# A change to a kernel

A Trainium2 kernel in raw Bass. Each change is traced through the code before it is run; then its result is given, and at the end why.

## The inputs

From the reference program:

~~~python
D_MODEL = 1024
BATCH = 1
SEQ = 2048
DEPTH = 1
DEC_BATCH = 1
DEC_SEQ = 32
PAST_LEN = 512
CHUNK = 64
WINDOW = 128
BAND_CHUNKS = WINDOW // CHUNK
CACHE_WIN = min(WINDOW, PAST_LEN)
HEAD_DIM = 64
N_Q_HEADS = 8
N_KV_HEADS = 2
GQA_GROUP = N_Q_HEADS // N_KV_HEADS
ATT_WIDTH = N_Q_HEADS * HEAD_DIM
KV_WIDTH = N_KV_HEADS * HEAD_DIM
ATT_SCALE = HEAD_DIM ** -0.5
RWKV_HEADS = 8
RWKV_HEAD = 64
RWKV_WIDTH = RWKV_HEADS * RWKV_HEAD
DECAY_LORA = 64
AAA_LORA = 64
GATE_LORA = 128
SHIFT_WIDTH = 3 * RWKV_WIDTH + DECAY_LORA + AAA_LORA + GATE_LORA
SHIFT_SPLITS = (RWKV_WIDTH, 2 * RWKV_WIDTH, 3 * RWKV_WIDTH,
                3 * RWKV_WIDTH + DECAY_LORA, 3 * RWKV_WIDTH + DECAY_LORA + AAA_LORA)
N_BRANCH = 2
GATE_WIDTH = N_BRANCH * D_MODEL
OFF_K = ATT_WIDTH
OFF_V = OFF_K + KV_WIDTH
OFF_RW = OFF_V + KV_WIDTH
OFF_GATE = OFF_RW + SHIFT_WIDTH
IN_WIDTH = OFF_GATE + GATE_WIDTH
D_FF = ((8 * D_MODEL + 3 * 256 - 1) // (3 * 256)) * 256
RMS_EPS = 1e-6
def setup_inputs(seed: int = 0) -> dict:
    key = jax.random.key(seed)
    ks = jax.random.split(key, 32)
    f32 = jnp.float32
    L = DEPTH
    nrm = lambda k, shape, scale: jax.random.normal(k, shape, f32) * scale
    return {
        'x_prompt': nrm(ks[0], (BATCH, SEQ, D_MODEL), 1.0),
        'x_sample': nrm(ks[1], (DEC_BATCH, DEC_SEQ, D_MODEL), 1.0),
        'cache_attn_k': nrm(ks[2], (L, DEC_BATCH, CACHE_WIN, N_KV_HEADS, HEAD_DIM), 1.0),
        'cache_attn_v': nrm(ks[3], (L, DEC_BATCH, CACHE_WIN, N_KV_HEADS, HEAD_DIM), 1.0),
        'state_rwkv': nrm(ks[4], (L, DEC_BATCH, RWKV_HEADS, RWKV_HEAD, RWKV_HEAD), 0.5),
        'state_shift': nrm(ks[5], (L, DEC_BATCH, 1, SHIFT_WIDTH), 1.0),
        'norm1_g': 1.0 + nrm(ks[6], (L, D_MODEL), 0.1),
        'w_in': nrm(ks[7], (L, D_MODEL, IN_WIDTH), D_MODEL ** -0.5),
        'attn_sinks': nrm(ks[8], (L, N_Q_HEADS), 1.0),
        'mu_shift': jax.random.uniform(ks[9], (L, SHIFT_WIDTH), f32),
        'w0': -1.0 + nrm(ks[10], (L, RWKV_WIDTH), 0.5),
        'w2': nrm(ks[11], (L, DECAY_LORA, RWKV_WIDTH), 0.5 * DECAY_LORA ** -0.5),
        'a0': nrm(ks[12], (L, RWKV_WIDTH), 0.1),
        'a2': nrm(ks[13], (L, AAA_LORA, RWKV_WIDTH), 0.5 * AAA_LORA ** -0.5),
        'g2': nrm(ks[14], (L, GATE_LORA, RWKV_WIDTH), GATE_LORA ** -0.5),
        'k_k': 1.0 + nrm(ks[15], (L, RWKV_WIDTH), 0.1),
        'k_a': 1.0 + nrm(ks[16], (L, RWKV_WIDTH), 0.1),
        'r_k': nrm(ks[17], (L, RWKV_HEADS, RWKV_HEAD), 0.1),
        'lnx_g': 1.0 + nrm(ks[18], (L, RWKV_WIDTH), 0.1),
        'lnx_b': nrm(ks[19], (L, RWKV_WIDTH), 0.02),
        'w_branch': nrm(ks[20], (L, N_BRANCH, ATT_WIDTH, D_MODEL), ATT_WIDTH ** -0.5),
        'w_out': nrm(ks[21], (L, D_MODEL, D_MODEL), D_MODEL ** -0.5),
        'norm2_g': 1.0 + nrm(ks[22], (L, D_MODEL), 0.1),
        'w_ffn_gate': nrm(ks[23], (L, D_MODEL, D_FF), D_MODEL ** -0.5),
        'w_ffn_up': nrm(ks[24], (L, D_MODEL, D_FF), D_MODEL ** -0.5),
        'w_ffn_down': nrm(ks[25], (L, D_FF, D_MODEL), D_FF ** -0.5),
        'final_norm_g': 1.0 + nrm(ks[26], (D_MODEL,), 0.1),
    }
def setup_inputs(seed=0):
    import zlib
    import numpy as np
    out = dict(_drawn_inputs(seed))
    spreads = {}
    factors = {'attn_sinks': 8.0, 'lnx_b': 8.0}
    for name, (base, spread) in spreads.items():
        noise = np.random.default_rng([zlib.crc32(name.encode()), seed]).standard_normal(out[name].shape)
        drawn = base * np.exp(spread * noise) if base else spread * noise
        out[name] = __import__('jax').numpy.asarray(drawn.astype(out[name].dtype))
    for name, factor in factors.items():
        out[name] = (out[name] * factor).astype(out[name].dtype)
    return out
~~~

## The kernel

This version passes the check below. Parts that the changes do not touch are left out, as marked.

~~~python
import itertools
from contextlib import ExitStack
import concourse.bass as bass
from concourse import mybir
F32 = mybir.dt.float32
F32R = mybir.dt.float32r
ALU = mybir.AluOpType
ACT = mybir.ActivationFunctionType
AX = mybir.AxisListType.X
D = 1024
CH = 64
NSAMP = 32
KD = D // 128
DFF = 2816
NFF = DFF // 128
GROUPS = (2, 4, 4, 4, 4, 4)
# ... lines 17 to 20 left out
NB = 4
# ... lines 22 to 28 left out
U_GA = NPL
U_BR = U_GA + KD
U_WO = U_BR + 2 * KD
# ... lines 32 to 45 left out
    return MT if b == NB - 1 else BT
def tokens(b):
    own = [(slice(0, BT), slice(CH + b * BT, CH + b * BT + BT))]
    return own + [(slice(BT, MT), slice(0, NSAMP))] if b == NB - 1 else own
def down_order(g, first):
    per = KD // g
    if not first:
        return [(d, k) for d in range(per) for k in range(g)]
    if g == 2:
        return [(0, 0), (1, 0), (2, 0), (0, 1), (1, 1), (2, 1), (3, 0), (3, 1)]
    return [(0, 0), (0, 1), (0, 2), (1, 0), (1, 1), (1, 2), (0, 3), (1, 3)]
def group_unit(s):
    return U_FF + sum(2 * g + KD for g in GROUPS[:s])
# ... lines 59 to 64 stand in the diff
        self.q = []
        self.h, self.cols = (2, HT) if width(b) > BT else (1, BT)
        self.half, self.spread = 0, self.h
    @property
    def last(self):
        return self.q[-1]
class Plan:
    def __init__(self):
        self.quanta, self.tiles, self.units, self.start, self.by = [], [], [], {}, {}
        self.slot, self.again, self.kept = [], [], {}
        for b in range(NB):
            self.begin("A", b)
            alone = NPL - 2 if b == 1 else NPL
            if b == 0:
                self.columns(("A", 0, 0, 0), ("A", 0, 1, 1))
            for i in range(2 if b == 0 else 0, alone):
                self.column("A", b, i, i)
            if alone < NPL:
                self.columns(("A", b, NPL - 2, NPL - 2), ("A", b, NPL - 1, NPL - 1))
            for g in GATES[b]:
                self.begin("G", g)
                at = [("G", g, i, U_GA + i if i < KD else U_BR + 2 * (i - KD)) for i in range(2 * KD)]
                self.columns(*at[:2])
                for c in at[2:-2]:
                    self.column(*c)
                self.columns(*at[-2:])
# ... lines 91 to 97 stand in the diff
            self.columns(("W", b, 0, U_WO), ("W", b, 1, U_WO + 1))
            for i in range(2, KD):
                self.column("W", b, i, U_WO + i)
        self.begin("late", 0)
# ... lines 102 to 114 stand in the diff
            self.piece[2 * (n // KD) + p // 4].append(n)
    def begin(self, stage, b):
        self.start[stage, b] = len(self.quanta)
    def tile(self, stage, b, i):
        t = Tile(stage, b, i, len(self.tiles))
        self.tiles.append(t)
        self.by[stage, b, i] = t
        return t
    def unit(self, source, parts):
        key = tuple(source)
        self.again.append(key in self.kept)
        if parts[0][0].stage in KEPT and key not in self.kept:
            self.kept[key] = len(self.kept)
        self.slot.append(self.kept.get(key))
        self.units.append(source)
        for t, p, k in parts:
            t.q.append(len(self.quanta))
            self.quanta.append((t, p, k))
    def column(self, stage, b, i, n):
        t = self.tile(stage, b, i)
        self.unit([(n, KD, 0)], [(t, k, k) for k in range(KD)])
    def columns(self, one, two):
        (a, na), (z, nz) = ((self.tile(*which), n) for *which, n in (one, two))
        for half in (0, 4):
            parts = [(t, p + k, half + k) for k in range(4) for t, p in ((a, 0), (z, 4))]
            self.unit([(na, 4, half), (nz, 4, half)], parts)
    def ffn(self, b, open_end):
        self.begin("F", b)
        for s, g in enumerate(GROUPS):
            for j in range(g):
                at = [(what, b, sum(GROUPS[:s]) + j, group_unit(s) + 2 * j + i) for i, what in enumerate(("Fg", "Fu"))]
                if s == j == 0:
                    self.columns(*at)
# ... lines 148 to 157 stand in the diff
        stage = "Fd" if half is None else f"Fd{half}"
        per = KD // g
        for first in range(0, KD, per):
            tiles = [self.tile(stage, b, s * KD + first + d) for d in range(per)]
            if half is not None:
                for t in tiles:
                    t.h, t.half = 1, half
            source = [(group_unit(s) + 2 * g + first + d, g, 0) for d in range(per)]
            self.unit(source, [(tiles[d], g * d + k, k) for d, k in down_order(g, first == 0)])
    def split(self, h):
        return 2 * self.fresh.index(h // 2) + h % 2
    def is_kept(self, h):
        return h >= 0 and not self.again[h // 2] and self.slot[h // 2] is not None
# ... lines 171 to 178 left out
def steps(engine, first, sample, final):
# ... lines 180 to 184 left out
    if engine == "V":
        s = ["ce1", "ce2"] * first + by("mx") + ["mx2"] + by("sub") + ["msk"] * (first or sample) + ["sk"]
        s += ["ksl", "n1", "zp"] + ["lwm"] * sample + ["scan", "sum", "den", "rec", "pn", "kt1", "kt2"] + ["ktm"] * sample
# ... lines 188 to 204 left out
    if engine == "A":
        s = ["ksq", "vt", "ksh", "z0", "z1", "z2", "z3", "a0", "a1", "a2", "a3", "ex", "es", "n2", "n3", "pm", "p", "ip"]
# ... lines 207 to 217 left out
class Pair:
    def __init__(self, g, b, before):
        self.g, self.b = g, b
        self.sample, self.first = g == NB * NPAIR, g == 0
# ... lines 222 to 228 left out
        self.base = {e: before.all(e) if before else 0 for e in ENGINES}
        self.before = before
# ... lines 231 to 248 left out
def pairs_of(plan):
    pairs = []
    for g in range(NB * NPAIR + 1):
        pairs.append(Pair(g, min(g // NPAIR, NB - 1), pairs[-1] if pairs else None))
    for b in range(NB):
# ... lines 254 to 258 left out
        for p, after in zip(own, own[1:] + [None]):
# ... lines 260 to 265 left out
        total = sum(w for w, _ in slots)
# ... lines 267 to 278 left out
def run(*streams):
    heads = []
    for i, s in enumerate(streams):
        for tag in s:
            heads.append([tag, i, s])
            break
    while heads:
        head = min(heads, key=lambda x: x[0:2])
# ... lines 287 to 298 left out
def hybrid_layer(nc, x, w, col, mats, loras, kv_cache, st_in, shift_in,
                 y, st_s, st_p, shift_s, shift_p, kv_s, kv_p):
    plan = Plan()
# ... lines 302 to 306 left out
    with ExitStack() as ctx:
# ... lines 308 to 402 left out
        dense = sem("dense_quanta")
# ... lines 404 to 425 left out
        def tile(stage, b, i):
            return plan.by[stage, b, i]
        def freed(t):
            e, n = plan.freed[t.n]
            return evac[e], n
        def bank(t):
            return plan.banks[t.n]
# ... lines 433 to 436 left out
        def sums(b, one):
            return PS[:, 6:8, 0:HT] if b == NB - 1 else PS[:, one, 0:BT]
        def view(ap, b):
            return ap.rearrange("p (h n) -> p h n", h=2) if b == NB - 1 else ap
        def loads(b):
            return 16 * sum(len(tokens(i)) for i in range(b + 1))
# ... lines 443 to 446 left out
        for h in range(2 * len(plan.units)):
            if plan.again[h // 2]:
                piece_loads[h] = 32 * (1 + sum(1 for g in piece_loads if g % 4 == h % 4))
            elif plan.is_kept(h):
                piece_stores[h] = 32 * (1 + sum(1 for g in piece_stores if g % 4 == h % 4))
# ... lines 452 to 462 left out
        SUMS = [("X", 1), ("N", 0), ("F", 0), ("N", 1), ("F", 1), ("N", 2), ("F", 2), ("F0", 3), ("F1", 3)]
        raw_out = [e1, acc]
        ring = [t[:] for t in (e1, acc, accn)] + [xin[:, 4 + i, :] for i in range(4)]
        def share(what, b):
            return slice(HT * int(what[1]), HT * int(what[1]) + HT) if what[1:] else slice(0, width(b))
        def final(what, b, k):
            return tile("Fd" + what[1:], b, (len(GROUPS) - 1) * KD + k)
# ... lines 470 to 492 left out
        def n2_tag(m, k, part):
            what, b = SUMS[m]
            if what == "X":
# ... lines 496 to 500 left out
            if what == "N":
# ... lines 502 to 507 left out
            if part in ("sq", "add"):
                return final(what, b, k).last + {"sq": 2.2, "add": 3.5}[part]
            end = final(what, b, KD - 1).last
            return end + {"ms": 4.9, "ln": 6.2, "ex": 7.4, "t": 10.0 + 3 * k}[part]
        @block.sync
        def _(sp):
# ... lines 514 to 533 left out
            def kept_again():
                for h in piece_loads:
# ... lines 536 to 538 left out
                    sp.wait_ge(dense, plan.piece[h - 4][-1] + 1)
# ... lines 540 to 544 left out
            def x_in():
                for b in range(1, NB):
                    for k in range(KD):
                        yield n2_tag(0, k, "ld") if b == 1 else n1_tag(b, k, "ld")
                        if k == 0 and b > 1:
                            sp.wait_ge(dense, Q["B", b - 1])
# ... lines 551 to 553 left out
            def x_res():
                for b in range(NB):
                    for k in range(KD):
# ... lines 557 to 559 left out
                        elif b < NB - 1:
                            yield n2_tag(mf(b - 1), k, "t") + 16.0
                            sp.wait_ge(y_st[k], 16 * b)
                        else:
                            yield Q["W", b] + 0.4 + 0.8 * k
                            if k == 0:
                                sp.wait_ge(dense, Q["W", b])
                        for own, there in tokens(b):
                            sp.dma_start(xres[b][:, k, own], x[:, k, there]).then_inc(xres_ld[k], 16)
            def gates_out():
                for b in range(NB):
                    for i in range(2 * KD):
                        t = tile("G", b, i)
                        yield t.last + 2.3
                        sp.wait_ge(*freed(t))
                        sp.dma_start(scr[b % 2][:, i, 0:width(b)], gst[:, i % 4, 0:width(b)]).then_inc(g_st[i % KD], 16)
            def gates_in():
                for b in range(NB):
                    T = width(b)
                    for d, k in itertools.product(range(KD), range(2)):
                        if d < 2:
                            yield Q["B", b] + 0.1 + 0.2 * d + 0.1 * k
                            if d == k == 0:
                                p = last_pair(b)
                                for s, e in ((V2, "V2"), (A2, "A2"), (G2, "G2"), (T2, "T2")):
# ... lines 585 to 591 stand in the diff
                        sp.dma_start(buf[:, k, 0:T], scr[b % 2][:, k * KD + d, 0:T]).then_inc(g_ld[d % 2][k], 16)
            def y_out():
                for b in range(NB - 1):
                    for k in range(KD):
                        yield n2_tag(mf(b), k, "t") + 1.0
                        sp.wait_ge(y_done, b * KD + k + 1)
                        for own, there in tokens(b):
                            sp.dma_start(y[:, k, there], xres[b][:, k, own]).then_inc(y_st[k], 16)
                first = CH + (NB - 1) * BT
                for f, cols in enumerate((((0, HT, first),), ((HT, BT, first + HT), (BT, MT, 0)))):
                    for k in range(KD):
                        yield n2_tag(len(SUMS) - 2 + f, k, "t") + 1.0
                        sp.wait_ge(y_done, (NB - 1 + f) * KD + k + 1)
                        for a, z, there in cols:
                            sp.dma_start(y[:, k, there:there + z - a], xlast[:, k, a:z]).then_inc(y_st[k], 16)
            def small():
# ... lines 608 to 625 left out
                sp.wait_ge(*freed(t))
# ... lines 627 to 643 left out
            sp.wait_ge(s_out, 16 * 6)
            for k in range(KD):
                sp.wait_ge(y_st[k], 16 * (NB - 1 + 3))
        @block.tensor
        def _(pe):
            def product():
                for n, (t, p, k) in enumerate(plan.quanta):
                    yield float(n)
                    piece, first = 2 * (n // KD) + p // 4, n == t.q[0]
                    if n == plan.piece[piece][0]:
                        if plan.again[piece // 2]:
                            pe.wait_ge(kept_ld[piece % 4], piece_loads[piece])
                        else:
# ... lines 657 to 667 stand in the diff
                        if t.stage == "A" and b == 0 and t.i < NRAW:
                            mv = (mh[0], ml[0])
                            if t.i == 0:
                                pe.wait_ge(raw_lo, k + 1)
                        elif t.stage == ("G" if b == 1 else "A") and t.i == (NRAW if b == 0 else 0):
                            pe.wait_ge(h_lo, KD * N1[b] + k + 1)
                    elif t.stage in ("Fg", "Fu"):
                        mv = (hh[b], hl[b])
                        if t.stage == "Fg" and t.i == 0:
                            pe.wait_ge(h_lo, KD * N2[b] + k + 1)
                    elif t.stage == "Ba":
                        mv = (ath, atl)
                        if t.i == 0 and first:
                            pe.wait_ge(V, last_pair(b).at("V", "atl"))
                    elif t.stage == "Br":
                        mv = (rwh, rwl)
                        if t.i == 0 and first:
                            pe.wait_ge(A2, last_pair(b).all("A2"))
                            pe.wait_ge(G2, last_pair(b).all("G2"))
                    elif t.stage == "W":
                        mv = (mh[b], ml[b])
                        if t.i == 0:
                            pe.wait_ge(m_lo, KD * b + k + 1)
# ... lines 691 to 696 stand in the diff
                    i = piece % 4
                    for a, (wt, mov) in enumerate(((wh[i], mv[0]), (wh[i], mv[1]), (wl[i], mv[0]))):
                        for f in range(t.h):
                            mm = pe.matmul(PS[:, bank(t) + f, 0:t.cols], wt[:, cols], mov[:, m, (t.half + f) * t.cols:(t.half + f + 1) * t.cols],
                                           start=(first and a == 0), stop=(n == t.last and a == 2))
                    mm.then_inc(dense, 1)
            def norm_sum(b, s, one):
                if b < NB - 1:
                    return pe.matmul(PS[:, one, 0:BT], mat[:, M_ONE], s[:, 0:BT], start=True, stop=True)
                for f in range(2):
                    mm = pe.matmul(PS[:, 6 + f, 0:HT], mat[:, M_ONE], s[:, f * HT:f * HT + HT], start=True, stop=True)
                return mm
            def norms1():
# ... lines 710 to 718 left out
            def norms2():
                for m, (what, b) in enumerate(SUMS):
# ... lines 721 to 723 left out
                    if what[0] == "F" and b >= NB - 2:
                        pe.wait_ge(n1_rs, 2 * len(USES))
                    if what[1:]:
                        pe.matmul(PS[:, 6 + int(what[1]), 0:HT], mat[:, M_ONE], accn[:, share(what, b)],
# ... lines 728 to 733 left out
            def tiles(c, src, dst, bank_, col_, lhs, rhs, j, w_=CH):
# ... lines 735 to 749 left out
            def fronts():
                for pr in pairs:
                    yield from front(pr)
            def tails():
                for pr in pairs:
                    yield from tail(pr)
            def front(pr):
                step = Order(pr, "T")
                W, n, b, prev = pr.w, pr.n, pr.b, pr.before
                def flat(t):
                    return t[:].rearrange("p a w -> p (a w)")[:, 0:4 * W]
                def xsl(plane, r=slice(0, 128), a=0, z=None):
                    return rw[r, plane, pr.c0 + a:pr.c0 + (W if z is None else z)]
# ... lines 763 to 767 left out
                pe.wait_ge(*freed(tile("A", b, NRW + 5)))
                if b == NB - 1:
                    pe.wait_ge(*freed(tile("G", b, 2 * KD - 1)))
# ... lines 771 to 782 left out
                def low_rank(bank_, r, m, plane, j):
                    return pe.matmul(PS[:, bank_, W * j:W * j + W], lora[r, m, 128 * j:128 * j + 128],
                                     xsl(plane, r), start=True, stop=True)
# ... lines 786 to 820 left out
                for j in range(4):
                    for c in pr.chs:
                        mm = tiles(c, own, home, 3 + c, 0, lambda r, j, par: ra[r, j * n + c, 1, :],
# ... lines 824 to 849 left out
                for j in range(4):
                    for c in pr.chs:
                        tiles(c, home, own, 5 + 2 * c, 0, of(yd[c]), of(xe[c]), j)
                for j in range(4):
                    for c in pr.chs:
                        mm = tiles(c, home, own, 5 + 2 * c, 256, of(xe[c]), of(yd[c]), j)
# ... lines 856 to 868 left out
                for j in range(4):
                    for c in pr.chs:
                        tiles(c, own, home, 4 + 2 * c, 0, part(xy[c], 1), part(xy[c], 0), j)
                for j in range(4):
                    for c in pr.chs:
                        tiles(c, own, home, 4 + 2 * c, 256, part(xy[c], 0), part(xy[c], 1), j)
                for j in range(4):
                    for c in pr.chs:
                        mm = tiles(c, own, home, 5 + 2 * c, 0, part(xy[c], 0), of(pts[c][0]), j)
# ... lines 878 to 884 left out
                for j in range(4):
                    for c in pr.chs:
                        tiles(c, home, own, 4 + 2 * c, 0, part(xy4[c], 1), part(xy4[c], 0), j)
                for j in range(4):
                    for c in pr.chs:
                        mm = tiles(c, home, own, 5 + 2 * c, 0, part(xy4[c], 0), of(pts[c][1]), j)
# ... lines 891 to 897 left out
                for j in range(4):
                    for c in pr.chs:
                        mm = tiles(c, own, home, 4 + 2 * c, 0, of(xd[c]), of(pts[c][2]), j)
# ... lines 901 to 903 left out
                for j in range(4):
                    for c in pr.chs:
                        mm = tiles(c, own, away, 3 + 2 * c, 0, lambda r, j, par: xsl(8 + j, r, CH * c, CH * c + CH),
# ... lines 907 to 913 left out
                for j in range(4):
                    for c in pr.chs:
                        mm = tiles(c, home, own, 4 + 2 * c, 0, of(pts[c][3]), lambda r, j, par: mat[r, M_ID, r], j)
# ... lines 917 to 924 left out
                for j in range(4):
                    for c in pr.chs:
                        mm = tiles(c, away, own, 4 + 2 * c, 0, lambda r, j, par: lm[c][r, par, j, CH:128],
# ... lines 928 to 931 left out
                for j in range(4):
                    for c in pr.chs:
                        tiles(c, own, home, 5 + 2 * c, 0, of(yd[c]), of(yo[c]), j)
                for j in range(4):
                    for c in pr.chs:
                        mm = tiles(c, own, home, 5 + 2 * c, 256, of(yo[c]), of(yd[c]), j)
# ... lines 938 to 944 left out
                for j in range(4):
                    for c in pr.chs:
                        tiles(c, home, own, 4 + 2 * c, 0, part(xy[c], 0), part(xy[c], 1), j)
                for j in range(4):
                    for c in pr.chs:
                        mm = tiles(c, home, own, 5 + 2 * c, 0, part(xy[c], 1), of(pts[c][3]), j)
# ... lines 951 to 962 left out
                elif prev:
# ... lines 964 to 966 left out
                for j in range(4):
                    first = tiles(0, own, home, 7, 0, lambda r, j, par: ra[r, j * n, 1, :], of(st), j, CV)
                    mm = tiles(0, own, away, 5, 0, lambda r, j, par: st[r, j, 0:CH], lambda r, j, par: ra[r, j * n, 0, :], j)
# ... lines 970 to 973 left out
                for j in range(4):
                    for c in pr.chs:
                        mm = tiles(c, own, home, 4 + 2 * c, 0, of(xd[c]), of(pts[c][4]), j)
# ... lines 977 to 986 left out
            def tail(pr):
                step = Order(pr, "T2")
                W, n, prev = pr.w, pr.n, pr.before
# ... lines 990 to 992 left out
                for c in pr.chs:
                    if c:
                        yield pr.t("Q1")
                        pe.wait_ge(V2, pr.at("V2", "oO0"))
                        for j in range(4):
                            first = tiles(c, own, home, b1_, 0, lambda r, j, par: ra[r, j * n + c, 1, :], of(st), j, CV)
                            mm = tiles(c, own, away, b0_, 0, lambda r, j, par: st[r, j, 0:CH], lambda r, j, par: ra[r, j * n + c, 0, :], j)
# ... lines 1000 to 1006 left out
                    for j in range(4):
                        mm = tiles(c, home, home, b1_, 0, of(pts[c][5]), of(rhs_[c]), j, CV)
# ... lines 1009 to 1032 left out
        def _(act):
# ... lines 1034 to 1042 left out
            def rounding():
                for h in (2 * u + i for u in plan.fresh for i in range(2)):
# ... lines 1045 to 1047 left out
                    if h >= 4:
                        act.wait_ge(dense, plan.piece[h - 4][-1] + 1)
# ... lines 1050 to 1053 left out
            def shifted():
                for b in range(NB):
                    for i in range(NRW):
                        t = tile("A", b, i)
                        yield max(t.last + 1.05, 20.5 + 1.4 * i) if b == 0 and i < NRAW else t.last + 1.05
                        act.wait_ge(dense, t.last + 1)
# ... lines 1060 to 1073 left out
                    act.wait_ge(*freed(tile("A", b, NRW - 1)))
# ... lines 1075 to 1079 left out
            def gate_tanh():
                for b in range(NB):
                    for i in range(2 * KD):
                        t = tile("G", b, i)
                        yield t.last + 1.05
                        act.wait_ge(dense, t.last + 1)
                        if i >= 4:
                            act.wait_ge(g_st[(i - 4) % KD], 32 * b + 16 * ((i - 4) // KD + 1))
                        elif b == 1:
# ... lines 1089 to 1091 left out
            def merged():
                for b in range(NB):
                    T = width(b)
                    for d in range(KD):
                        yield tile("Br", b, d).last + 3.2
                        act.wait_ge(m_sum, b * KD + d + 1)
                        act.activation(mh[b][:, d, 0:T], acc[:, 0:T], ACT.Copy).then_inc(m_hi, 1)
            def ffn():
                for b in range(NB):
                    T = width(b)
                    for j in range(NFF):
                        t = tile("Fg", b, j)
                        yield t.last + (2.2 if b == NB - 1 else 1.05)
                        act.wait_ge(dense, t.last + 1)
                        if j:
                            act.wait_ge(f_acc, b * NFF + j)
                        if j == 0:
                            act.wait_ge(h_lo, KD * (N2[b] + 1))
                        tanh_table()
                        if b == NB - 1:
                            act.wait_ge(f_s, j + 1)
                            act.activation(e2[:, 0:T], e1[:, 0:T], ACT.Tanh, scale=0.5).then_inc(f_t, 1)
                        else:
                            act.activation(view(e1[:, 0:T], b), psv(t), ACT.Tanh, scale=0.5).then_inc(f_t, 1)
                        yield tile("Fu", b, j).last + (3.4 if b == NB - 1 else 2.3)
                        act.wait_ge(f_acc, b * NFF + j + 1)
                        if j == 0:
# ... lines 1119 to 1124 stand in the diff
            def raw_first():
                for k in range(KD):
                    yield n1_tag(0, k, "rawhi")
                    act.wait_ge(xin_ld[k], loads(0))
                    act.activation(mh[0][:, k, :], xin[:, k, 0:BT], ACT.Copy, scale=cst[:, C_N1 + k:C_N1 + k + 1]).then_inc(raw_hi, 1)
            def norm1():
                for u, b in enumerate(USES):
                    bb = min(b, NB - 1)
                    T = width(bb)
                    for k in range(KD):
                        if b == NB:
                            yield n1_tag(b, k, "rawhi")
                            act.wait_ge(*freed(tile("W", bb, k)))
                            act.wait_ge(dense, free_h(True, b, k))
# ... lines 1139 to 1144 left out
                        else:
                            src = xlast[:, k, 0:T]
                            act.wait_ge(*freed(tile("W", bb, k)))
# ... lines 1148 to 1165 left out
                    for k in range(KD) if b < NB else ():
                        yield n1_tag(b, k, "hi")
                        act.wait_ge(h_t, KD * N1[b] + k + 1)
                        if b:
                            act.wait_ge(dense, free_h(True, b, k))
                        act.activation(hh[bb][:, k, 0:T], nt[k % 2][:, 0:T], ACT.Copy).then_inc(h_hi, 1)
            def norm2(which):
                sq = [acc, e1]
                for m in which:
                    what, b = SUMS[m]
                    own = share(what, b)
                    for k in range(KD):
                        yield n2_tag(m, k, "sq")
                        if what == "X":
                            act.wait_ge(xin_ld[k], loads(b))
                            if k == 0:
                                act.wait_ge(*freed(tile("A", 0, NRAW - 1)))
                        else:
                            act.wait_ge(*freed(tile("W", b, k) if what == "N" else final(what, b, k)))
                        if k == 0 and what == "N" and b == 0:
                            act.wait_ge(h_lo, KD * (N1[1] + 1))
                        if k == 0 and what[0] == "F":
                            act.wait_ge(h_lo, KD * (N2[b] + 1))
                        if k == 1 and what[0] == "F":
                            act.wait_ge(f_lo, NFF * (b + 1))
                        if k == 1 and what == "N":
# ... lines 1192 to 1198 left out
                    if what == "F":
                        act.wait_ge(h_t, KD * (N2[b] + 1))
                    done = sum(KD for w_, _ in SUMS[:m] if w_ == "F")
                    sum_ = PS[:, 6 + int(what[1]), 0:HT] if what[1:] else PS[:, 7, 0:BT]
# ... lines 1203 to 1209 left out
                    for k in range(KD) if what[0] != "F" else ():
                        yield n2_tag(m, k, "hi")
                        act.wait_ge(h_t, KD * (N1 if what == "X" else N2)[b] + k + 1)
                        act.wait_ge(dense, free_h(what == "X", b, k))
                        act.activation(hh[b][:, k, own], ring[k % 7][:, own], ACT.Copy).then_inc(h_hi, 1)
            def fronts():
                for pr in pairs:
                    yield from front(pr)
            def tails():
                for pr in pairs:
                    yield from tail(pr)
            def front(pr):
# ... lines 1222 to 1289 left out
                if pr.before:
                    act.wait_ge(G2, pr.before.all("G2"))
# ... lines 1292 to 1343 left out
        def _(pool):
# ... lines 1345 to 1356 left out
            def fronts():
                for pr in pairs:
                    yield from front(pr)
            def tails():
                for pr in pairs:
                    yield from tail(pr)
            def front(pr):
# ... lines 1364 to 1402 left out
                if pr.before:
                    pool.wait_ge(V2, pr.before.at("V2", "ob"))
# ... lines 1405 to 1418 left out
        def _(dve):
# ... lines 1420 to 1430 left out
                                                op0=ALU.mult, op1=ALU.add)
            def merged_rest():
                for b in range(NB):
                    T = width(b)
                    for d in range(KD):
                        yield tile("Br", b, d).last + 4.4
                        dve.wait_ge(m_hi, b * KD + d + 1)
                        dve.tensor_tensor(ml[b][:, d, 0:T], acc[:, 0:T], mh[b][:, d, 0:T], ALU.subtract).then_inc(m_lo, 1)
            def ffn_rest():
                for b in range(NB):
                    T = width(b)
                    for j in range(NFF):
                        newest = j + 1 in itertools.accumulate(GROUPS)
# ... lines 1444 to 1449 stand in the diff
                    bb = min(b, NB - 1)
                    T = width(bb)
                    for k in range(KD):
                        yield n1_tag(b, k, "lo")
                        dve.wait_ge(h_hi, KD * N1[b] + k + 1)
                        dve.tensor_tensor(hl[bb][:, k, 0:T], nt[k % 2][:, 0:T], hh[bb][:, k, 0:T], ALU.subtract).then_inc(h_lo, 1)
            def norm2_rest():
                for m, (what, b) in enumerate(SUMS):
                    T = width(b)
                    for k in range(KD) if what[0] != "F" else ():
                        yield n2_tag(m, k, "lo")
                        dve.wait_ge(h_hi, KD * (N1 if what == "X" else N2)[b] + k + 1)
                        dve.tensor_tensor(hl[b][:, k, 0:T], ring[k % 7][:, 0:T], hh[b][:, k, 0:T], ALU.subtract).then_inc(h_lo, 1)
            def projections():
                for b in range(NB):
                    for i in range(NRW):
                        t = tile("A", b, i)
                        if b == 0 and i < NRAW:
                            yield max(t.last + 1.05, 20.0 + 1.4 * i)
                            dve.wait_ge(dense, t.last + 1)
# ... lines 1470 to 1486 left out
                    if b:
                        yield t.last + 3.2
                        dve.wait_ge(lmu, b if b < NB - 1 else b + 1)
                        dve.wait_ge(*freed(t))
# ... lines 1491 to 1499 left out
                    for i in range(6):
                        t = tile("A", b, NRW + i)
                        yield t.last + 1.05
                        dve.wait_ge(dense, t.last + 1)
# ... lines 1504 to 1507 left out
                        if i == 4 and b:
                            dve.wait_ge(lead_kv, b)
                        if t.h == 1:
                            dve.tensor_copy(kvp[:, i - 4, CH:KS], psv(t)).then_inc(evac["V"], 1)
                        else:
                            dve.tensor_copy(kvp[:, i - 4, CH:CH + HT], PS[:, k, 0:HT])
                            dve.tensor_copy(kvp[:, i - 4, CH + HT:KS], PS[:, k + 1, 0:BT - HT])
                            dve.tensor_copy(kvp[:, i - 4, KS + CH:KS + CH + NSAMP],
                                            PS[:, k + 1, BT - HT:HT]).then_inc(evac["V"], 1)
            def merged():
                for b in range(NB):
                    T = width(b)
                    buf = gb3 if b == NB - 1 else gb
# ... lines 1521 to 1527 stand in the diff
                                dve.wait_ge(m_sum, b * KD + d)
                            if k == 0 and d == 0 and b == 0:
                                dve.wait_ge(h_lo, KD * (N1[1] + 1))
                            if k == 0 and d == 0 and b:
                                dve.wait_ge(n2_add, (KD - 1) * (mf(b - 1) + 1 if b < NB - 1 else mf(b - 1)))
                            dve.scalar_tensor_tensor(out=view(out[:, 0:T], b), in0=view(buf[d % 2][:, k, 0:T], b), scalar=1.0,
                                                     in1=psv(t), op0=ALU.add, op1=ALU.mult).then_inc(evac["V"], 1)
                        yield t.last + 2.2
                        dve.wait_ge(*freed(t))
                        if b or d:
                            dve.wait_ge(m_lo, b * KD + d)
                        if b and d == 0:
                            dve.wait_ge(f_lo, NFF * b)
                        dve.tensor_tensor(acc[:, 0:T], e1[:, 0:T], e2[:, 0:T], ALU.add).then_inc(m_sum, 1)
            def residual(t, b, k):
                if t.spread > t.h:
                    xr = xlast[:, k, HT * t.half:HT * t.half + HT]
                    dve.scalar_tensor_tensor(out=xr, in0=psv(t), scalar=0.5, in1=xr,
                                             op0=ALU.mult, op1=ALU.add).then_inc(evac["V"], 1)
                    return
                xr = xres[b][:, k, 0:width(b)]
                dve.scalar_tensor_tensor(out=view(xr, b), in0=psv(t), scalar=0.5, in1=view(xr, b),
                                         op0=ALU.mult, op1=ALU.add).then_inc(evac["V"], 1)
            def output():
                for b in range(NB):
                    for k in range(KD):
                        t = tile("W", b, k)
                        yield t.last + 1.05
                        dve.wait_ge(dense, t.last + 1)
                        dve.wait_ge(xres_ld[k], loads(b))
                        residual(t, b, k)
# ... lines 1559 to 1567 stand in the diff
                                continue
                            yield t.last + 2.4
                            dve.wait_ge(f_t, b * NFF + j + 1)
                            dve.scalar_tensor_tensor(out=view(e1[:, 0:T], b), in0=view(e1[:, 0:T], b), scalar=1.0, in1=psv(t),
                                                     op0=ALU.add, op1=ALU.mult).then_inc(evac["V"], 1)
                            u = tile("Fu", b, j)
                            yield max(u.last + 1.05, t.last + 2.5)
                            dve.wait_ge(dense, u.last + 1)
                            dve.wait_ge(*freed(t))
                            if b or j:
                                dve.wait_ge(f_lo, b * NFF + j)
# ... lines 1579 to 1593 stand in the diff
                yield t.last + 1.05
                dve.wait_ge(dense, t.last + 1)
                if j == 0:
                    dve.wait_ge(n1_rs, 2 * len(USES))
                else:
                    dve.wait_ge(f_acc, b * NFF + j)
                dve.tensor_tensor(view(e1[:, 0:T], b), psv(t), r, ALU.mult).then_inc(evac["V"], 1)
                dve.wait_ge(*freed(t))
                dve.sem_inc(f_s, 1)
                yield t.last + 3.4
                dve.wait_ge(f_t, b * NFF + j + 1)
                dve.scalar_tensor_tensor(out=e1[:, 0:T], in0=e2[:, 0:T], scalar=1.0, in1=e1[:, 0:T],
                                         op0=ALU.add, op1=ALU.mult).then_inc(f_v, 1)
                yield max(u.last + 1.05, t.last + 3.5)
                dve.wait_ge(dense, u.last + 1)
# ... lines 1609 to 1611 left out
                dve.wait_ge(*freed(u))
# ... lines 1613 to 1621 left out
            def norm1():
                for u, b in enumerate(USES):
                    T = width(min(b, NB - 1))
                    if b == NB:
                        yield from last_raw(b, u, T)
# ... lines 1627 to 1652 left out
            def norm2(which):
                sq = [acc, e1]
                for m in which:
                    what, b = SUMS[m]
                    own = share(what, b)
# ... lines 1658 to 1663 left out
                    for k in range(KD):
# ... lines 1665 to 1667 left out
                        if what[0] == "F":
                            scaled(xr, xr, C_NF, k, rs[:, own]).then_inc(y_done, 1)
                            continue
                        first, gain = (KD * N1[b], C_N1) if what == "X" else (KD * N2[b], C_N2)
# ... lines 1672 to 1674 left out
            def fronts():
                for pr in pairs:
                    yield from front(pr)
            def tails():
                for pr in pairs:
                    yield from tail(pr)
            def front(pr):
# ... lines 1682 to 1737 left out
                if pr.before:
                    dve.wait_ge(G, pr.before.at("G", "lb"))
# ... lines 1740 to 1755 left out
                step("sum")
                dve.tensor_reduce(m2_, heads(smn), AX, ALU.add).then_inc(V, 1)
                own("sum")
# ... lines 1759 to 1781 left out
                if pr.before:
                    dve.wait_ge(T2, pr.before.at("T2", f"o1{pr.before.chs[-1]}"))
# ... lines 1784 to 1812 left out
                if pr.before:
                    dve.wait_ge(V2, pr.before.at("V2", f"st2{pr.before.chs[-1]}"))
# ... lines 1815 to 1821 left out
                if pr.before:
                    dve.wait_ge(V2, pr.before.at("V2", "on"))
# ... lines 1824 to 1838 left out
                if pr.before:
                    dve.wait_ge(V2, pr.before.at("V2", "gate"))
# ... lines 1841 to 1852 left out
                def grow(name, st_, bank_, k, src, dst):
                    for c in pr.chs:
# ... lines 1855 to 1858 left out
                        for par, what in enumerate(("E", "O")):
                            r = dst(c, par)
                            tt_(f"{name}{what}{c}", pts[c][k][r], pts[c][k - 1][src(c, par)], q8(bank_ + 2, r), ALU.add)
# ... lines 1862 to 1890 left out
            def tail(pr):
# ... lines 1892 to 1919 left out
                for c in pr.chs:
# ... lines 1921 to 1935 left out
                    for what in (output, state) if c == pr.chs[-1] else (state, output):
                        what(c)
# ... lines 1938 to 1978 left out
def kernel(**inputs):
    import numpy as np
    import concourse.bacc as bacc
    from concourse.bass_utils import run_bass_kernel_spmd
# ... lines 1983 to 2002 left out
    first = 0
    for g in GROUPS:
# ... lines 2005 to 2007 left out
        for j in range(KD):
            part = np.zeros((D, 128), f32)
            part[0:128 * g] = a["w_ffn_down"][0][128 * first:128 * (first + g), 128 * j:128 * j + 128]
            units.append(part)
# ... lines 2012 to 2016 left out
    col = np.concatenate([cols(a[n][0]) for n in ("mu_shift", "w0", "a0", "k_k", "k_a")]
# ... lines 2018 to 2057 left out
~~~

## The check

Each version is built for the chip and then run in the instruction-level simulator with its race detector on. The run must end, and the outputs must be finite and agree with the reference within bounds. A version can fail by a data race, a semaphore race, a deadlock, NaN or inf, wrong values, a read of memory that it has not written, or a refusal by the build. The simulator fills memory that was never written with NaN and refuses most reads of bytes that still belong to an earlier tile.

## Change 1, to the kernel above

~~~diff
--- before.py
+++ after.py
@@ -59,6 +59,8 @@
 NU = group_unit(len(GROUPS))
 NRAW = 7
 KEPT = ("G", "Fg", "Fu", "Fd")
+def plane(s, k):
+    return k + 2 if s == 0 else k
 class Tile:
     def __init__(self, stage, b, i, n):
         self.stage, self.b, self.i, self.n = stage, b, i, n
@@ -91,7 +93,11 @@
             if b:
                 self.ffn(b - 1, b == NB - 1)
             self.begin("B", b)
-            for d in range(KD):
+            a0, r0, a1, r1 = (self.tile(what, b, d) for d in range(2) for what in ("Ba", "Br"))
+            for one, two, side in ((a0, a1, 0), (r0, r1, 4)):
+                self.unit([(U_BR + 1, 4, side), (U_BR + 3, 4, side)],
+                          [(one, k, k) for k in range(4)] + [(two, 4 + k, k) for k in range(4)])
+            for d in range(2, KD):
                 a, r = self.tile("Ba", b, d), self.tile("Br", b, d)
                 self.unit([(U_BR + 2 * d + 1, KD, 0)], [(a, k, k) for k in range(4)] + [(r, 4 + k, k) for k in range(4)])
             self.begin("W", b)
@@ -102,13 +108,23 @@
         self.down(NB - 2, len(GROUPS) - 1)
         self.ffn(NB - 1, False)
         self.begin("end", 0)
-        self.freed, self.banks = [], []
+        self.freed, holder, turn = [], {}, 0
         count = {"A": 0, "V": 0}
         for t in self.tiles:
             e = "A" if t.stage == "G" else "V"
             count[e] += 1
             self.freed.append((e, count[e]))
-            self.banks.append(2 * (t.n % 3) if t.spread == 2 else t.n % 3)
+        self.banks, self.held = [0] * len(self.tiles), [()] * len(self.tiles)
+        before = None
+        for t in sorted(self.tiles, key=lambda t: t.q[0]):
+            if before and before.spread != t.spread:
+                turn = 2 if t.spread == 2 else min(range(3), key=lambda k: holder[k].q[0])
+            before, first = t, turn * t.spread
+            turn = (turn + 1) % 3
+            mine = range(first, first + t.spread)
+            self.banks[t.n] = first
+            self.held[t.n] = sorted({holder[k].n for k in mine if k in holder})
+            holder.update({k: t for k in mine})
         self.fresh = [u for u, again in enumerate(self.again) if not again]
         self.piece = [[] for _ in range(2 * len(self.units))]
         for n, (_, p, _) in enumerate(self.quanta):
@@ -148,10 +164,12 @@
                 else:
                     for c in at:
                         self.column(*c)
+                if s == 1 and j == 0:
+                    self.down(b, 0)
             if b == NB - 1 and s == len(GROUPS) - 1:
                 for f in range(2):
                     self.down(b, s, f)
-            elif not (open_end and s == len(GROUPS) - 1):
+            elif s and not (open_end and s == len(GROUPS) - 1):
                 self.down(b, s)
     def down(self, b, s, half=None):
         g = GROUPS[s]
@@ -585,7 +603,7 @@
                                     sp.wait_ge(s, p.all(e))
                         else:
                             t = tile(("Ba", "Br")[k], b, d - 2)
-                            yield t.last + 2.0
+                            yield max(t.last, tile("Br", b, 0).last + 1.3 if d > 2 else 0) + 2.0
                             sp.wait_ge(*freed(t))
                         sp.wait_ge(g_st[d], 32 * (b + 1))
                         buf = (gb3 if b == NB - 1 else gb)[d % 2]
@@ -657,11 +675,8 @@
                             pe.wait_ge(hi_done, plan.split(piece) + 1)
                             pe.wait_ge(lo_done, plan.split(piece) + 1)
                     b = t.b
-                    if first and t.n >= 3:
-                        pe.wait_ge(*freed(plan.tiles[t.n - 3]))
-                        for before in plan.tiles[t.n - 2:t.n]:
-                            if before.spread != t.spread:
-                                pe.wait_ge(*freed(before))
+                    for before in plan.held[t.n] if first else ():
+                        pe.wait_ge(*freed(plan.tiles[before]))
                     m = k
                     if t.stage in ("A", "G"):
                         mv = (hh[b], hl[b])
@@ -691,6 +706,7 @@
                     else:
                         mv = (fh[b], fl[b])
                         s = t.i // KD
+                        m = plane(s, k)
                         if t.stage != "Fd1" and n < tile(t.stage, b, s * KD).q[0] + KD:
                             pe.wait_ge(f_lo, NFF * b + sum(GROUPS[:s]) + k + 1)
                     cols = slice(128 * (p % 4), 128 * (p % 4) + 128)
@@ -1119,6 +1135,7 @@
                             for s in range(KD):
                                 act.wait_ge(g_st[s], 32 * (b + 1) if b == NB - 1 else 32 * (b + 2))
                         k = j - sum(g for i, g in enumerate(GROUPS) if sum(GROUPS[:i + 1]) <= j)
+                        k = plane(0 if j < GROUPS[0] else 1, k)
                         act.activation(fh[b][:, k, 0:T], acc[:, 0:T], ACT.Copy).then_inc(f_hi, 1)
                         if b == NB - 1 and j == NFF - 1:
                             log_table()
@@ -1444,6 +1461,7 @@
                         yield tile("Fu", b, j).last + (4.6 if b == NB - 1 else 2.35 if newest else 3.5)
                         dve.wait_ge(f_hi, b * NFF + j + 1)
                         k = j - sum(g for i, g in enumerate(GROUPS) if sum(GROUPS[:i + 1]) <= j)
+                        k = plane(0 if j < GROUPS[0] else 1, k)
                         dve.tensor_tensor(fl[b][:, k, 0:T], acc[:, 0:T], fh[b][:, k, 0:T], ALU.subtract).then_inc(f_lo, 1)
             def norm1_rest():
                 for b in USES[:-1]:
@@ -1521,7 +1539,7 @@
                     for d in range(KD):
                         for what, out, k in (("Ba", e1, 0), ("Br", e2, 1)):
                             t = tile(what, b, d)
-                            yield t.last + 1.05
+                            yield max(t.last, tile("Br", b, 0).last + 1.2 if d else 0) + 1.05
                             dve.wait_ge(dense, t.last + 1)
                             dve.wait_ge(g_ld[d % 2][k], 16 * (b * 4 + d // 2 + 1))
                             if k == 0 and b * KD + d:
@@ -1559,9 +1577,10 @@
             def ffn():
                 for b in range(NB):
                     T = width(b)
-                    j = 0
                     for s, g in enumerate(GROUPS):
-                        for j in range(j, j + g):
+                        for j in range(sum(GROUPS[:s]), sum(GROUPS[:s]) + g):
+                            if s == 1 and j == GROUPS[0] + 1:
+                                yield from down(b, 0)
                             t = tile("Fg", b, j)
                             if b == NB - 1:
                                 yield from scaled_pair(b, j, T)
@@ -1579,15 +1598,17 @@
                             dve.tensor_tensor(view(acc[:, 0:T], b), view(e1[:, 0:T], b), psv(u), ALU.mult).then_inc(f_acc, 1)
                             dve.wait_ge(f_acc, b * NFF + j + 1)
                             dve.sem_inc(evac["V"], 1)
-                        j += 1
-                        for f in ("0", "1") if b == NB - 1 and s == len(GROUPS) - 1 else ("",):
-                            for d in range(KD):
-                                t = tile("Fd" + f, b, s * KD + d)
-                                yield t.last + 1.05
-                                dve.wait_ge(dense, t.last + 1)
-                                if s:
-                                    dve.wait_ge(*freed(tile("Fd", b, s * KD + d - KD)))
-                                residual(t, b, d)
+                        if s:
+                            yield from down(b, s)
+            def down(b, s):
+                for f in ("0", "1") if b == NB - 1 and s == len(GROUPS) - 1 else ("",):
+                    for d in range(KD):
+                        t = tile("Fd" + f, b, s * KD + d)
+                        yield t.last + 1.05
+                        dve.wait_ge(dense, t.last + 1)
+                        if s:
+                            dve.wait_ge(*freed(tile("Fd", b, s * KD + d - KD)))
+                        residual(t, b, d)
             def scaled_pair(b, j, T):
                 t, u = tile("Fg", b, j), tile("Fu", b, j)
                 r = view(nrs[:, 0:T], b)
~~~

### Trace

1. Diff, in order.
 - `plane(s, k)`: group 0 of the FFN hidden planes moves from 0,1 to 2,3.
 - Branch stage: `Ba0,Br0,Ba1,Br1` are created in that order. Two mixed units run as a0, a1, then r0, r1.
 - Banks: `t.n % 3` becomes a rotation over first-quantum order, with `held` listing the previous holders.
 - `down(b, 0)` moves behind the first column pair of group 1.
 - SP `gates_in` and DVE `merged` tags are raised.
 - PE waits become waits on `held` tiles only.
 - PE down reads, ACT `fh` writes and DVE `fl` writes use `plane`.
 - DVE `ffn` emits `down(b, 0)` before j=3.

2. Hidden planes. With GROUPS[0]=2, j=0,1 write planes 2,3; j=2 gives k=0, plane 0; j=3 plane 1; j=4 plane 2. Does j=2 overwrite anything that down 0 still reads? Down 0 reads `m = plane(0, k)` = 2,3, while j=2 writes 0. Planes 2,3 are next written by j=4 and j=5. Their `acc` comes after `dve.wait_ge(dense, u.last + 1)` with u=Fu j=4, which PE issues after down 0. `dense` is incremented by the matmuls, and matmuls complete in program order, so that closes. Planes 2,3 at the start of a block follow the previous block's last down, or the "late" one before block 3. No index exceeds 3.

3. Down 0 and its producers. PE order is Fg0,Fu0,Fg1,Fu1,Fg2,Fu2,down 0,Fg3. The wait `f_lo >= NFF*b + k + 1` asks for j=0,1 only. DVE emits j=2 whole, then at `j == GROUPS[0] + 1` = 3 the eight residuals, then j=3. Tile creation is the same, so the V counts in `freed` match: Fg2, Fu2, Fd0..7, Fg3. For s=1 `freed(tile("Fd", b, s*KD + d - KD))` names a tile already evacuated. No cycle. The old running `j` is replaced by `sum(GROUPS[:s])`, giving 0, 2, 6, 10, 14, 18: equal.

4. Branch weights. Formerly unit U_BR+1 gave rows 0..3 to Ba0 and rows 4..7 to Br0. Now side 0 loads rows 0..3 of U_BR+1 and U_BR+3, and side 4 loads rows 4..7. Positions p=0..3 use the first piece and 4..7 the second; `cols` uses `p % 4`; `m = k` is 0..3. The values are the same. There are 2+6=8 units per block as before, so the ring parity of pieces is unchanged. The source keys are not in KEPT stages.

5. Branch order. With B = Q["B",b]: a0.last=B+3, a1.last=B+7, r0.last=B+11, r1.last=B+15. DVE tags: Ba0 4.05, Br0 12.05, sum 13.2, Ba1 max(7, 12.2)+1.05=13.25, Br1 16.05, sum 17.2. `merged_rest` d=0 is at 11+4.4=15.4, before the sum at 17.2 that waits `m_lo >= b*KD+1`. Does Ba1 overwrite e1 early? It waits `m_sum` first. SP: Ba0 5, Br0 13, Ba1 14.3, Br1 17, each behind its own evacuation. r1 needs a0's bank, Ba2 needs a1's; DVE frees a1 after r0, which PE has already issued. No deadlock.

6. Rotation for narrow tiles. Spread 1 uses banks 0..2, each waiting for its own last holder. On 2 to 1, `min(..., key=holder[k].q[0])` picks a bank whose wide holder is in `held`. On 1 to 2, `turn = 2` gives banks 4,5; the next tiles take 0,1 and 2,3 with the narrow holders in `held`. Between product tiles every bank has its wait, and a freed count of a wide tile covers both its banks.

7. The pairs also use PSUM: front writes banks 3 to 7 (`3 + c`, `3 + 2*c`, `4 + 2*c`, `5 + 2*c`, and for chunk 0 banks 7 and 5). The rotation's `holder` knows product tiles only. Which wide tiles can meet a pair?
 - A of block 3: it follows B and W of block 2. Br0 waits `A2` and `G2` of block 2's last pair, and W's data passes `g_ld`, issued after SP waited V2, A2, G2 and T2. Banks 4,5 are quiet there. Closed.
 - Front of block 3 waits `freed(tile("G", 3, 2*KD-1))`, so the wide A and G tiles are gone. FFN of block 2 is narrow and stays in 0..2. Closed.
 - B of block 3 is wide again and follows narrow tiles, so Ba0 takes `turn = 2`, banks 4,5.

8. Was Ba0 of block 3 there before? NPL is 14+6=20 from the widths (SHIFT_WIDTH 1792, plus 768). Before it come A 80, G 64 (one set of 16 per block), F 92+92+84, B 48, W 24: 484 tiles. 484 % 3 = 1, so Ba0 had banks 2,3 and Br0, n=485, had banks 4,5. Br0 touched 4,5 only after `pe.wait_ge(A2, last_pair(b).all("A2"))` and the G2 wait. Now Ba0 writes 4,5 first, Ba1 takes 0,1 and Br0 takes 2,3.

9. Which waits guard Ba0 now? `held` gives the last wide holder of 4,5, a tile of A/G block 3, long freed. The stage wait is `pe.wait_ge(V, last_pair(b).at("V", "atl"))`, the attention low half. Neither names T2 or V2. Is the last pair's tail finished by then? Front puts chunk 0's state products in banks 7 (`of(st)`) and 5 (`lhs st[r, j, 0:CH]`). The tail repeats that same pair for later chunks in `b1_` and `b0_` and writes another product to `b1_`; V2 then reads the output. So bank 5 carries the recurrent output of chunk 0 into the tail. The separate A2/G2 waits on Br0, and SP's V2/A2/G2/T2 waits at B+0.1, exist because the tail may still run at B. Moving r0 from B+4 to B+8 lets the two attention tiles run under that tail.

10. Could queue order close it? PE order covers matmuls only; the readers of bank 5 are on other engines, and PE needs a semaphore from them. The Trainium skill's PSUM page says a TensorE write against a VectorE or ScalarE access in one bank and quadrant is a collision, and asks for a guard by bank. Ba0's `start=True` also clears the written bits of that bank. The lines for `b0_`, `b1_`, and for the place of `atl` in V, are left out; if `atl` were last behind all V2 reads, the order would hold, but nothing printed shows that.

11. Weighing. Planes, counts, weights and tags close. The open place is Ba0 of block 3 writing banks 4,5: its stage wait is V `atl`, and nothing printed shows that the last pair's tail is done with bank 5. Expected first: a PSUM race between Ba0's matmul and the tail's read. Wrong sums would be second. The hidden position of `atl` is what could save it.

Verdict before the run: it fails with a data race (chance of passing: 40 in 100).

### Result

The version passed the check. It also gave the right result on a Trainium2 chip.

## Why change 1 passed

A near version deadlocked:

~~~text
DeadlockException: Deadlock detected!
simulate(): machine quiescent with 31 timeline(s) still parked — deadlock:
  core 0 I-29278: parked on SemWait { wait: SyncWait { sync_type: semaphore, id: 161, ant_name: Some("m_sum"), wait_mode: sem_ge_imm, wait_value: Some(1), wait_reg: None }, receive_overhead_ns: 8 }
  core 0 I-33028: parked on SemWait { wait: SyncWait { sync_type: semaphore, id: 188, ant_name: Some("pe_front"), wait_mode: sem_ge_imm, wait_value: Some(145), wait_reg: None }, receive_overhead_ns: 8 }
[cut]
~~~

From that version to this one:

~~~diff
--- before.py
+++ after.py
@@ -94,5 +94,5 @@
                 self.ffn(b - 1, b == NB - 1)
             self.begin("B", b)
-            a0, a1, r0, r1 = (self.tile(what, b, d) for what in ("Ba", "Br") for d in range(2))
+            a0, r0, a1, r1 = (self.tile(what, b, d) for d in range(2) for what in ("Ba", "Br"))
             for one, two, side in ((a0, a1, 0), (r0, r1, 4)):
                 self.unit([(U_BR + 1, 4, side), (U_BR + 3, 4, side)],
@@ -109,6 +109,5 @@
         self.ffn(NB - 1, False)
         self.begin("end", 0)
-        self.freed, self.banks, self.held = [], [], []
-        holder, turn = {}, 0
+        self.freed, holder, turn = [], {}, 0
         count = {"A": 0, "V": 0}
         for t in self.tiles:
@@ -116,11 +115,14 @@
             count[e] += 1
             self.freed.append((e, count[e]))
-            if t.n and self.tiles[t.n - 1].spread != t.spread:
-                turn = 2 if t.spread == 2 else min(range(3), key=lambda k: holder[k].n)
-            first = turn * t.spread
+        self.banks, self.held = [0] * len(self.tiles), [()] * len(self.tiles)
+        before = None
+        for t in sorted(self.tiles, key=lambda t: t.q[0]):
+            if before and before.spread != t.spread:
+                turn = 2 if t.spread == 2 else min(range(3), key=lambda k: holder[k].q[0])
+            before, first = t, turn * t.spread
             turn = (turn + 1) % 3
             mine = range(first, first + t.spread)
-            self.banks.append(first)
-            self.held.append({holder[k].n for k in mine if k in holder})
+            self.banks[t.n] = first
+            self.held[t.n] = sorted({holder[k].n for k in mine if k in holder})
             holder.update({k: t for k in mine})
         self.fresh = [u for u, again in enumerate(self.again) if not again]
@@ -674,5 +676,5 @@
                             pe.wait_ge(lo_done, plan.split(piece) + 1)
                     b = t.b
-                    for before in sorted(plan.held[t.n]) if first else ():
+                    for before in plan.held[t.n] if first else ():
                         pe.wait_ge(*freed(plan.tiles[before]))
                     m = k
~~~

`freed(t)` takes its number from creation order: the loop over `self.tiles` raises `count[e]` and stores it. DVE must therefore evacuate "V" tiles in creation order. The easiest place to break this was the branch stage, where PE now finishes a0, a1, r0, r1 while `merged` on DVE still goes Ba0, Br0, then Ba1, Br1.

With `a0, r0, a1, r1 = ...` the counts are n+1, n+2, n+3, n+4, matching DVE. After Br0's evacuation the semaphore stands at n+2, so `dve.wait_ge(*freed(t))` before the add into `acc` is met.

The near version created a0, a1, r0, r1. Br0 was then numbered n+3, but DVE had made only n+2 evacuations, and the next one, Ba1, stands behind this wait in its own stream. The sum never ran, hence the timeline parked on `m_sum` with `wait_value: Some(1)`: the first sum of block 0. The `pe_front` wait for 145 is likely a consequence.

Since creation order now differs from PE order, banks and `held` are taken from `sorted(self.tiles, key=lambda t: t.q[0])`, so the rotation follows the order in which PE opens tiles. Rotating by creation order with this numbering was not run. The deciding rule, a count that only later work of the same stream can supply, comes from the code; the message confirms it.

The trace in hindsight. Step 5 is where the real risk lay. It worked out tags and said "each behind its own evacuation", but never set `freed` counts against DVE's order; step 3 did that only for the FFN. Numbering Ba0, Br0, Ba1, Br1 from `count[e] += 1` would have shown both the danger and its closure.

Steps 9 to 11 turned an unproved order into the forecast. The 484 tiles of step 8 recount correctly, and they put the old Ba0 on banks 2,3, with bank 3 also used by the pairs (`3 + c`), behind the same `atl` wait. So sharing pair banks behind `atl` was not new; only the bank numbers were. Step 9 also assumed a later chunk in the last tail, though that pair is the sample pair with `NSAMP` 32 against `CH` 64, and its `chs` is not printed. The passing version has no such race according to the race detector; which line orders bank 5 is not visible.

To carry over. When a change makes the tensor engine finish tiles in another order than they are evacuated, number the counts from creation order and compare them with the evacuating engine's loop, above all where that engine waits on its own count.
